# Network forward pass with decayed recurrence, pooling, latent attention and feed-forward blocks

A Trainium2 kernel in raw Bass, and a series of changes to it. Each change is traced through the code, then its result is given.

Sync, GpSimd, scalar, tensor and vector engines each run their own instruction stream over statically placed SBUF buffers and eight PSUM banks. Weights arrive in two `raw` slots, the scalar engine copies them into `whi`, the vector engine subtracts to form `wlo`, and `three` multiplies the parts into a ring of four banks. `groups_done` counts finished groups and `evacuated` counts drained ones, so that `bank_free` can hand a bank back. The seven `LEVELS` build decayed scores in `SD`, the `up` and `project` loops form the feed-forward blocks, and the attention runs four quarters of four heads through `banks[7]`. The order between accesses across engines, and much of the order on one engine, comes from hand-counted semaphores.

## The inputs

The reference program's inputs, by name, type and shape:

~~~text
x: float32 [1, 512, 1024]
lb_param: float32 [1, 512]
w_in: float32 [1, 1024, 3584]
w_out: float32 [1, 1024, 1024]
conv_w: float32 [1, 3, 512]
ffn_w_up: float32 [1, 1024, 5632]
ffn_conv_w: float32 [1, 3, 5632]
ffn_w_down: float32 [1, 2816, 1024]
hgrn_norm_g: float32 [1, 512]
pre_mix_g: float32 [1, 1024]
post_mix_g: float32 [1, 1024]
pre_ffn_g: float32 [1, 1024]
post_ffn_g: float32 [1, 1024]
ffn_pre_norm_2: float32 [2, 1024]
ffn_pre_wg_2: float32 [2, 1024, 2816]
ffn_pre_wu_2: float32 [2, 1024, 2816]
ffn_pre_wd_2: float32 [2, 2816, 1024]
mix_norm_2: float32 [2, 1024]
ffn_post_norm_2: float32 [2, 1024]
ffn_post_wg_2: float32 [2, 1024, 2816]
ffn_post_wu_2: float32 [2, 1024, 2816]
ffn_post_wd_2: float32 [2, 2816, 1024]
pool_w_2: float32 [1, 4, 256, 256]
pool_scale_2: float32 [1, 1024]
kv_in_norm_2: float32 [1024]
w_dkv_2: float32 [1024, 192]
ckv_norm_2: float32 [128]
w_uk_2: float32 [128, 16, 128]
w_uv_2: float32 [128, 16, 128]
q_lora_norm_2: float32 [1, 256]
w_dq_2: float32 [1, 1024, 256]
w_uq_2: float32 [1, 256, 16, 192]
w_o_2: float32 [1, 2048, 1024]
final_norm_2: float32 [1024]
~~~

## The kernel

This version passes the check below. Parts that the changes do not touch are left out, as marked.

~~~python
from contextlib import ExitStack
import concourse.bass as bass
from concourse import mybir
F32 = mybir.dt.float32
F32R = mybir.dt.float32r
BF16 = mybir.dt.bfloat16
U8 = mybir.dt.uint8
ACT = mybir.ActivationFunctionType
ALU = mybir.AluOpType
AX_X = mybir.AxisListType.X
P = 128
T = 512
D = 1024
DT = D // P
FF = 2816
FT = FF // P
TC = T // P
UC = 256
UNIT = DT * UC
HH = 4
NH = 16
NOPE = 128
ROPE = 64
QR = 2
EPS = 1e-6
RING = 4
LEVELS = [1, 2, 4, 8, 16, 32, 64]
QUARTERS = 4
DOWN = [8, 8, 6]
VECTORS = [("pre_mix_g", 8), ("post_mix_g", 8), ("pre_ffn_g", 8), ("post_ffn_g", 8),
# ... lines 31 to 33 left out
COL = {}
# ... lines 35 to 38 left out
NVEC = _at
PHASES = [("x_in", 0, 8), ("w_in", 14, 32), ("levels", 0, 4 * (len(LEVELS) + 1)), ("cross", 0, 8),
# ... lines 41 to 44 left out
UB, GB = {}, {}
# ... lines 46 to 50 left out
UNITS = _u
# ... lines 52 to 55 left out
XG = {n: 8 * j for j, n in enumerate(["w_in", "w_out", "up0", "up1", "pool", "up2", "kv", "up3", "dq", "up4"])}
NORM = {n: j for j, n in enumerate(["pre_mix", "post_mix", "pre_ffn", "post_ffn", "pre0", "mix0", "post0",
# ... lines 58 to 65 left out
def build(nc, A, out):
    ctx = ExitStack()
    with ctx:
        def sb(name, shape, dt=F32, where=ctx):
            return where.enter_context(nc.sbuf_tensor(name, shape, dt))
        def sem(name):
            return ctx.enter_context(nc.semaphore(name))
# ... lines 73 to 76 left out
        R = sb("R", [P, T])
# ... lines 78 to 104 left out
        Q = sb("Q", [P, 2048], F32, hg)
        V = sb("V", [P, TC * 512], F32, hg)
        G = sb("G", [P, 2048], F32, hg)
        GBt = sb("GBt", [P, 2048], F32, hg)
        GC = sb("GC", [P, 2048], F32, hg)
        CH = sb("CH", [P, 2048], F32, hg)
        SD = sb("SD", [P, HH * TC * P], F32, hg)
        SC = sb("SC", [P, HH * 6 * P], F32, hg)
        hg.close()
        yb = ExitStack()
        Y0 = sb("Y0", [P, DT * T], F32, yb)
        rows = sb("rows", [P, 3 * P], F32, yb)
        wide_masks = sb("wide_masks", [P, 8 * P], mybir.dt.int32, yb)
        yb.close()
        pl = ExitStack()
        PW = 16 + T
        PU = sb("PU", [P, DT * PW], F32, pl)
        PA = sb("PA", [P, 2 * PW], F32, pl)
        PB = sb("PB", [P, 2 * PW], F32, pl)
# ... lines 124 to 130 left out
        Z = sb("Z", [P, DT * T], F32, fin)
# ... lines 132 to 138 left out
        KN = sb("KN", [P, 4 * T], F32, at)
        QN = sb("QN", [P, 4 * T], F32, at)
        VV = sb("VV", [P, TC * 512], F32, at)
# ... lines 142 to 150 left out
        PT = sb("PT", [P, 10 * P], F32, at)
        at.close()
        QRr = Prb[:, 0:2 * T]
        def probs(h):
            return work[:, 2 * T:2 * T + 10 * P] if h % 2 == 0 else Prb[:, :]
        banks = [ctx.enter_context(nc.psum_tensor(f"bank{b}", [P, 512], F32)) for b in range(8)]
# ... lines 157 to 192 left out
        decay_vec = sem("decay_vec")
        decay_act = sem("decay_act")
        q_silu = sem("q_silu")
        mixb_part = sem("mixb_part")
        mixb_ready = sem("mixb_ready")
        level_arg = sem("level_arg")
        scores_cleared = sem("scores_cleared")
        masks_ready = sem("masks_ready")
        level_exp = sem("level_exp")
        level_ready = sem("level_ready")
        cross_arg = sem("cross_arg")
        cross_exp = sem("cross_exp")
        cross_ready = sem("cross_ready")
        osq_ready = sem("osq_ready")
# ... lines 207 to 235 left out
        def tile(t, k, n=T):
            return t[:, k * n:(k + 1) * n] if isinstance(k, int) else t[:, bass.ds(k * n, n)]
# ... lines 238 to 240 left out
        def slot(t, n, kt=DT, width=UC):
            return t[:, n * UNIT:n * UNIT + kt * width].rearrange("p (k c) -> p k c", k=kt)
        fk, lb_ = fkb[:, 0:2048], fkb[:, 2048:4096]
        @block.sync
        def _(sp):
# ... lines 246 to 275 left out
            def up(name, wg, wu):
                with sp.Fori(0, FF // UC) as i:
                    for s, w in enumerate((wg, wu)):
                        load(i * 2 + (UB[name] + s), s, [(slot(raw, s), w[:, :, bass.ds(i * UC, UC)])])
            def kp(w):
                return w.rearrange("(k p) c -> p k c", p=P)
# ... lines 282 to 285 left out
            def ffn(n, which, l, unroll=False):
                up(f"up{n}", kp(A[f"ffn_{which}_wg_2"][l]), kp(A[f"ffn_{which}_wu_2"][l]))
                column_blocks(f"down{n}", kp(A[f"ffn_{which}_wd_2"][l]), DOWN, unroll)
            ffn(1, "pre", 0)
            for u in range(2):
                load(UB["pool"] + u, u, [(slot(raw, u, 4), A["pool_w_2"][0, 2 * u:2 * u + 2].rearrange(
                    "g (t p) c -> p (g t) c", p=P))])
            sp.wait_ge(groups_done, GB["pool"])
            sp.dma_start(inv[:, :], A["inv_count"].to_broadcast([P, 4 * T])).then_inc(inv_loaded, 16)
            ffn(2, "post", 0)
# ... lines 296 to 298 left out
            load(UB["kv"] + 1, 1, [(kr[:, :, 0:ROPE], dkv[:, :, P:P + ROPE]),
                                   (kr[:, :, ROPE:P], dkv[:, :, P:P + ROPE])])
            sp.wait_ge(groups_done, GB["kv"])
            sp.dma_start(rope_kv[:, :], A["rope"]).then_inc(rope_kv_loaded, 16)
            ffn(3, "pre", 1)
            dq = kp(A["w_dq_2"][0])
            for u in range(2):
                load(UB["dq"] + u, u, [(slot(raw, u, DT, P), dq[:, :, u * P:(u + 1) * P])])
            sp.wait_ge(groups_done, GB["dq"])
            sp.dma_start(rope_q[:, :], A["rope"]).then_inc(rope_q_loaded, 16)
            uk = A["w_uk_2"].rearrange("r h d -> r (h d)")
# ... lines 310 to 335 left out
        def _(pool):
            nc.gpsimd.memset(ones[:, :], 1.0).then_inc(ones_ready, 1)
            acc_steps = [0]
            squares = [0]
            def sum_squares(name, t, signal, base):
                j = NORM[name]
                if j:
                    pool.wait_ge(sums_ready, j)
                for k in range(DT):
                    pool.wait_ge(signal, base + k + 1)
                    x = tile(t, k)
                    if k == 0:
                        nc.gpsimd.tensor_tensor(acc[:, :], x, x, ALU.mult).then_inc(acc_step, 1)
                    else:
                        pool.wait_ge(acc_step, acc_steps[0])
                        nc.gpsimd.tensor_tensor(sq[:, :], x, x, ALU.mult).then_inc(square_ready, 1)
                        squares[0] += 1
                        pool.wait_ge(square_ready, squares[0])
                        nc.gpsimd.tensor_tensor(acc[:, :], acc[:, :], sq[:, :], ALU.add).then_inc(
                            acc_step if k < DT - 1 else acc_ready, 1)
                    if k < DT - 1:
                        acc_steps[0] += 1
            sum_squares("pre_mix", xT, evacuated, GB["x_in"])
            sum_squares("post_mix", Y0, evacuated, GB["w_out"])
            sum_squares("pre_ffn", xT, resid_ready, 0)
            sum_squares("post_ffn", Y1, evacuated, GB["down0"])
            sum_squares("pre0", xT, resid_ready, DT)
            sum_squares("mix0", xT, evacuated, GB["down1"])
            sum_squares("post0", xT, evacuated, GB["pool"])
            sum_squares("kv_pre1", xT, evacuated, GB["down2"])
            sum_squares("mix1", xT, evacuated, GB["down3"])
            sum_squares("post1", xT, evacuated, GB["w_o"])
            sum_squares("final", xT, evacuated, GB["down4"])
        @block.scalar
        def _(a):
# ... lines 371 to 374 left out
                    v.rearrange("(k p) -> k p", p=P))
                a.dma_start(rows[COL[name]:COL[name] + n, 0:P], v).then_inc(rows_loaded, 16)
            taps = A["ffn_conv_w"].rearrange("a b (k p) -> (a b k) p", p=P)
            a.dma_start(rows[0:88, P:2 * P], taps[0:88]).then_inc(rows_loaded, 16)
            a.dma_start(rows[0:44, 2 * P:3 * P], taps[88:132]).then_inc(rows_loaded, 16)
            for dst, name in ((ident, "ident"), (perm, "perm"), (identb, "identb"), (causal, "causal"),
                              (wide_masks, "masks")):
                a.dma_start(dst[:, :], A[name]).then_inc(consts_loaded, 16)
            def split_hi(n, s, signal=None, value=None):
                a.wait_ge(raw_ready[s], (n - s) * 8 + 16)
                if signal is not None:
                    a.wait_ge(signal, value)
                nc.scalar.activation(whi[:, s * UNIT:(s + 1) * UNIT], raw[:, s * UNIT:(s + 1) * UNIT],
                                     ACT.Copy).then_inc(whi_ready, 1)
            def xg_hi(signal, value, t, gain, k, w=None):
                a.wait_ge(signal, value)
                nc.scalar.activation(tile(xghi, k), tile(t, k), ACT.Copy,
                                     scale=1.0 if gain is None else col(gain, k if w is None else w)
                                     ).then_inc(xghi_ready, 1)
# ... lines 394 to 396 left out
            for k in range(DT):
                xg_hi(evacuated, k + 1, xT, "pre_mix_g", k)
            def root(name):
                a.wait_ge(rstd_part, NORM[name] + 1)
                nc.scalar.activation(R[:, :], R[:, :], ACT.Sqrt).then_inc(root_ready, 1)
            def root_of(t, signal, value):
                a.wait_ge(signal, value)
                nc.scalar.activation(t, t, ACT.Sqrt).then_inc(small_root, 1)
# ... lines 405 to 407 left out
            for n in range(14):
                read = 2 * (n + 1) if n < 10 else 20 + 4 * (n - 9) if n < 12 else 28 + 2 * (n - 11)
                split_hi(n + 2, n % 2, groups_done, g0 + read)
                if n == 3:
                    a.wait_ge(evacuated, g0 + 4)
                    nc.scalar.activation(lb_, fk, ACT.Abs).then_inc(decay_act, 1)
                    a.wait_ge(decay_act, 1)
                    nc.scalar.activation(lb_, lb_, ACT.Exp, scale=-1.0).then_inc(decay_act, 1)
                    a.wait_ge(decay_act, 2)
                    nc.scalar.activation(lb_, lb_, ACT.Ln, bias=1.0).then_inc(decay_act, 1)
                if n == 4:
                    a.wait_ge(decay_vec, 2)
                    nc.scalar.activation(fk, fk, ACT.Exp).then_inc(decay_act, 1)
                    a.wait_ge(evacuated, g0 + 8)
                    nc.scalar.activation(Q[:, :], Q[:, :], ACT.Silu).then_inc(q_silu, 1)
            a.wait_ge(evacuated, g0 + 32)
            nc.scalar.activation(G[:, :], G[:, :], ACT.Silu).then_inc(q_silu, 1)
            for k in range(4):
                a.wait_ge(mixb_ready, k + 1)
                nc.scalar.activation(tile(xghi, 4 + k), tile(GBt, k), ACT.Copy).then_inc(xghi_ready, 1)
            for l in range(len(LEVELS)):
# ... lines 429 to 441 left out
            def project(name, ksplit, gain=None, goff=0, unroll=False):
                nk = len(ksplit)
                for i in steps(a, 2, unroll):
                    for b in range(2):
                        for j in range(nk):
                            s = (b * nk + j) % 2
                            n = i * (2 * nk) + (UB[name] + b * nk + j + 2)
                            if unroll and n >= UNITS:
                                continue
                            if j < nk - 1:
                                split_hi(n, s, parts_used, i * (2 * nk - 2) + (MB[name] + b * (nk - 1) + j + 1))
                            else:
                                split_hi(n, s, groups_done, i * 4 + (GB[name] + 2 * b + 2))
                        if gain:
                            for f in range(2):
                                k = i * 4 + (2 * b + f)
                                xg_hi(evacuated, k + (GB[name] + 1), xT, gain, k, k + goff)
            project("w_out", [8])
            root("post_mix")
            for k in range(DT):
                xg_hi(resid_ready, k + 1, xT, "pre_ffn_g", k)
            def up(m, conv=False):
                name = f"up{m}"
                gb, hb = GB[name], FT * m
                with a.Fori(0, FT // 2) as i:
                    for f in range(2):
                        if conv:
                            a.wait_ge(evacuated, i * 4 + (gb + f + 1))
                            nc.scalar.activation(tile(Tt, f), tile(Ut, f), ACT.Copy,
                                                 scale=cw[:, bass.ds(i * 2 + (2 * 2 * FT + f), 1)]
                                                 ).then_inc(tap_ready, 1)
                    for f in range(2):
                        if conv:
                            a.wait_ge(conv_ready, i * 4 + (f + 1))
                        else:
                            a.wait_ge(evacuated, i * 4 + (gb + f + 1))
                        nc.scalar.activation(tile(Tt, f), tile(Tt, f), ACT.Silu).then_inc(silu_ready, 1)
                    split_hi(i * 2 + (UB[name] + 2), 0, groups_done, i * 4 + (gb + 2))
                    for f in range(2):
                        if conv:
                            a.wait_ge(evacuated, i * 4 + (gb + f + 3))
                            nc.scalar.activation(tile(At, f), tile(Ut, f), ACT.Copy,
                                                 scale=cw[:, bass.ds(i * 2 + (2 * 2 * FT + FT + f), 1)]
                                                 ).then_inc(tap_ready, 1)
                    for f in range(2):
                        a.wait_ge(gated_ready, i * 2 + (hb + f + 1))
                        nc.scalar.activation(tile(ahi, i * 2 + f), tile(At, f), ACT.Copy).then_inc(ahi_ready, 1)
                    split_hi(i * 2 + (UB[name] + 3), 1, groups_done, i * 4 + (gb + 4))
# ... lines 490 to 503 left out
                                     ).then_inc(xghi_ready, 1)
            for u in range(2):
                split_hi(UB["pool"] + u + 2, u, groups_done, GB["pool"] + 4 * (u + 1))
            for k in range(DT):
                a.wait_ge(groups_done, GB["pool"] + DT)
                xg_hi(evacuated, GB["pool"] + k + 1, xT, "ffn_post_norm_2", k)
            root("post0")
            up(2)
            project("down2", DOWN, "kv_in_norm_2")
            root("kv_pre1")
            for u in range(2):
                split_hi(UB["kv"] + u + 2, u, groups_done, GB["kv"] + u + 1)
            root_of(kvt[:, T:2 * T], evacuated, GB["kv"] + 3)
            a.wait_ge(groups_done, GB["kv"] + 2)
            for k in range(DT):
                xg_hi(evacuated, GB["down2"] + k + 1, xT, "ffn_pre_norm_2", k, 8 + k)
            up(3)
            project("down3", DOWN, "mix_norm_2", 8)
            root("mix1")
            for u in range(2):
                split_hi(UB["dq"] + u + 2, u, groups_done, GB["dq"] + u + 1)
            root_of(PT[:, 0:T], evacuated, GB["dq"] + 4)
            for j in range(1 + QR):
                a.wait_ge(latent_ready, j + 1 if j else 1)
                dst = ckhi[:, :] if j == 0 else tile(cqhi, j - 1)
                src = Ut[:, 0:T] if j == 0 else tile(At, j - 1)
                nc.scalar.activation(dst, src, ACT.Copy).then_inc(latent_hi, 1)
            with a.Fori(0, QUARTERS) as q:
                split_hi(q * 2 + (UB["attn"] + 2), 0, groups_done, q * 16 + (GB["attn"] + 12))
                split_hi(q * 2 + (UB["attn"] + 3), 1, groups_done, q * 16 + (GB["attn"] + 14))
                def exps(h):
                    for i in range(TC):
# ... lines 536 to 539 left out
                        nc.scalar.activation(probs(h)[:, off:off + (i + 1) * P], ring[i][:, 0:(i + 1) * P],
                                             ACT.Exp, bias=negmax[:, c:c + 1], scale=float((NOPE + ROPE) ** -0.5),
                                             accum_out=rowsum[:, c:c + 1]).then_inc(exp_ready, 1)
                exps(0)
                for h in range(4):
                    if h < 3:
                        exps(h + 1)
                    a.wait_ge(turned_ready, q * 12 + (3 * h + 1))
                    nc.scalar.activation(PT[:, 0:4 * P], banks[4][:, 0:4 * P], ACT.Copy).then_inc(turned_act, 1)
                    a.wait_ge(turned_ready, q * 12 + (3 * h + 3))
                    nc.scalar.activation(PT[:, 7 * P:10 * P], banks[6][:, 0:3 * P], ACT.Copy).then_inc(turned_act, 1)
                    a.wait_ge(out_ready, q * 4 + (h + 1))
                    nc.scalar.activation(tile(oThi, q * 4 + h), banks[7][:, :], ACT.Copy).then_inc(outhi_ready, 1)
            project("w_o", [8, 8], "ffn_post_norm_2", 8)
            root("post1")
            up(4)
            project("down4", DOWN, unroll=True)
            root("final")
        @block.tensor
        def _(pe):
            def unit_ready(n):
                pe.wait_ge(wlo_ready, n + 1)
            def three(bank, whi_, wlo_, xhi, xlo, first, last):
                nc.tensor.matmul(bank, wlo_, xhi, start=first, stop=False)
                nc.tensor.matmul(bank, whi_, xlo, start=False, stop=False)
                return nc.tensor.matmul(bank, whi_, xhi, start=False, stop=last)
            def bank_free(g):
                pe.wait_ge(evacuated, g - RING + 1)
            def sum_norm(name):
                j = NORM[name]
                pe.wait_ge(acc_ready, j + 1)
                if j:
                    pe.wait_ge(rstd_part, j)
                if j == 0:
                    for c in range(TC):
                        m = nc.tensor.matmul(misc[:, c:c + 1], acc[:, c * P:(c + 1) * P], ones[:, 0:1],
                                             start=True, stop=True)
                    m.then_inc(rcol_sums, 1)
                nc.tensor.matmul(stat[:, :], ones[:, :], acc[:, :], start=True, stop=True).then_inc(sums_ready, 1)
            pe.wait_ge(rows_loaded, 16 * (len(VECTORS) + 2))
            pe.wait_ge(consts_loaded, 16 * 5)
            nc.tensor.transpose(misc[:, 0:NVEC], rows[0:NVEC, 0:P], ident[0:NVEC, 0:NVEC])
            nc.tensor.transpose(misc[:, P:P + 88], rows[0:88, P:2 * P], ident[0:88, 0:88])
# ... lines 583 to 595 left out
            def up_unit(n, s, g, xg, order=range(DT)):
                unit_ready(n)
                w, wl = slot(whi, s), slot(wlo, s)
                for f in range(2):
                    bank_free(g + f)
                    bank = ring[(2 * s + f) % RING][:, :]
                    for pos, k in enumerate(order):
                        if f == 0 and s == 0:
                            pe.wait_ge(xg_ready, XG[xg] + pos + 1)
                        m = three(bank, w[:, k, f * P:(f + 1) * P], wl[:, k, f * P:(f + 1) * P],
                                  tile(xghi, k), tile(xglo, k), pos == 0, pos == DT - 1)
# ... lines 607 to 621 left out
            for s in range(2):
                up_unit(12 + s, s, GB["w_in"] + 28 + 2 * s, "w_in")
            g = GB["levels"]
            for l in range(len(LEVELS) + 1):
                if l == 0:
                    pe.wait_ge(q_silu, 1)
                    pe.wait_ge(decay_act, 4)
                    pe.wait_ge(evacuated, GB["levels"])
                else:
                    pe.wait_ge(level_ready, 2 * l)
                for h in range(HH):
                    bank_free(g)
                    for c in range(TC):
# ... lines 635 to 673 left out
            def project(name, ksplit, hi, lo, ready, base, order=None, unroll=False):
                nk, total = len(ksplit), sum(ksplit)
                order = order or list(range(total))
                for i in steps(pe, 2, unroll):
                    for b in range(2):
                        pos0 = 0
                        for j, kt in enumerate(ksplit):
                            s = (b * nk + j) % 2
                            unit_ready(i * (2 * nk) + (UB[name] + b * nk + j))
                            w, wl = slot(whi, s, kt), slot(wlo, s, kt)
                            for f in range(2):
                                if j == 0:
                                    bank_free(i * 4 + (GB[name] + 2 * b + f))
                                for pos in range(pos0, pos0 + kt):
                                    k = order[pos]
                                    if b == 0 and f == 0:
                                        pe.wait_ge(ready, base + pos + 1)
                                    m = three(ring[2 * b + f][:, :], w[:, k - pos0, f * P:(f + 1) * P],
                                              wl[:, k - pos0, f * P:(f + 1) * P], tile(hi, k), tile(lo, k),
                                              pos == 0, pos == total - 1)
                                if j == nk - 1:
                                    m.then_inc(groups_done, 1)
                            if j < nk - 1:
                                m.then_inc(parts_used, 1)
                            pos0 += kt
            project("w_out", [8], xghi, xglo, xg_ready, XG["w_out"], [4, 5, 6, 7, 0, 1, 2, 3])
            sum_norm("post_mix")
            def ffn(m, norm):
                sum_norm(norm)
                name = f"up{m}"
                with pe.Fori(0, FT // 2) as i:
                    for s in range(2):
                        up_unit(i * 2 + (UB[name] + s), s, i * 4 + (GB[name] + 2 * s), name)
                project(f"down{m}", DOWN, ahi, alo, act_ready, FT * m, unroll=(m == 4))
# ... lines 708 to 711 left out
            for u in range(2):
                unit_ready(UB["pool"] + u)
                w, wl = slot(whi, u, 4), slot(wlo, u, 4)
                for gg in range(2):
                    for f in range(2):
                        g = GB["pool"] + 4 * u + 2 * gg + f
                        bank_free(g)
                        for kt in range(2):
                            k = 2 * (2 * u + gg) + kt
                            pe.wait_ge(xg_ready, XG["pool"] + k + 1)
                            c = slice(f * P, (f + 1) * P)
                            m = three(ring[g % RING][:, :], w[:, 2 * gg + kt, c], wl[:, 2 * gg + kt, c],
# ... lines 724 to 726 left out
            def narrow(name, norm):
                sum_norm(norm)
                for u in range(2):
# ... lines 730 to 732 left out
                    for k in range(DT):
                        pe.wait_ge(xg_ready, XG[name] + k + 1)
                        m = three(ring[u][:, :], w[:, k, :], wl[:, k, :], tile(xghi, k), tile(xglo, k),
                                  k == 0, k == DT - 1)
                    m.then_inc(groups_done, 1)
            narrow("kv", "kv_pre1")
            pe.wait_ge(small_step, 1)
            nc.tensor.matmul(ring[2][:, :], ones[:, :], kvt[:, 0:T], start=True, stop=True).then_inc(groups_done, 1)
            pe.wait_ge(evacuated, GB["kv"] + 2)
            nc.tensor.matmul(ring[3][:, :], perm[:, :], Ut[:, T:2 * T], start=True, stop=True
                             ).then_inc(groups_done, 1)
# ... lines 744 to 753 left out
            nc.tensor.matmul(ring[2][:, :], ones[:, :], PT[:, T:2 * T], start=False, stop=True
                             ).then_inc(groups_done, 2)
            pe.wait_ge(latent_split, 1 + QR)
            scale_w0 = whi[:, 0:UNIT], wlo[:, 0:UNIT]
            w1 = whi[:, UNIT:2 * UNIT], wlo[:, UNIT:2 * UNIT]
            with pe.Fori(0, QUARTERS) as q:
                gb = GB["attn"]
                unit_ready(q * 2 + UB["attn"])
                for n in range(12):
                    bank_free(q * 16 + (gb + n))
                    bank = ring[n % RING][:, :]
                    x = n % 4
                    c = slice(x * P, (x + 1) * P)
# ... lines 767 to 790 left out
                def scores(h):
# ... lines 792 to 794 left out
                    for i in range(TC):
                        if h:
                            pe.wait_ge(exp_ready, q * 16 + (4 * (h - 1) + i + 1))
                        n = (i + 1) * P
                        nc.tensor.matmul(ring[i][:, 0:n], QN[:, h * T + i * P:h * T + (i + 1) * P],
# ... lines 800 to 806 left out
                for h in range(4):
# ... lines 808 to 812 left out
                        for j in range(i + 1):
                            bank, at_ = [(banks[4], i), (banks[5], i - 1), (banks[6], i - 2), (banks[6], 2)][j]
                            m = nc.tensor.transpose(bank[:, at_ * P:(at_ + 1) * P],
                                                    probs(h)[:, (off + j) * P:(off + j + 1) * P], ident[:, :])
                            if i == TC - 1 and j != 2:
                                m.then_inc(turned_ready, 1)
                    if h:
                        pe.wait_ge(outlo_ready, q * 4 + h)
                    seg = 0
                    for j in range(TC):
                        if j == 0:
                            pe.wait_ge(turned_act, q * 8 + (2 * h + 1))
                        elif j == 1:
                            pe.wait_ge(turned_vec, q * 4 + (h + 1))
                        elif j == 2:
                            pe.wait_ge(turned_act, q * 8 + (2 * h + 2))
                        n = (TC - j) * P
                        m = nc.tensor.matmul(banks[7][:, j * P:T], VV[:, j * 512 + h * P:j * 512 + (h + 1) * P],
                                             PT[:, seg:seg + n], start=(j == 0), stop=(j == TC - 1))
                        seg += n
                    m.then_inc(out_ready, 1)
                pe.wait_ge(outlo_ready, q * 4 + 4)
            project("w_o", [8, 8], oThi, oTlo, outlo_ready, 0)
            ffn(4, "post1")
            sum_norm("final")
            g = GB["x_out"]
            for c in range(TC):
                for half in range(2):
# ... lines 841 to 850 left out
        def _(v):
            def split_lo(n, s):
                v.wait_ge(whi_ready, n + 1)
                c = slice(s * UNIT, (s + 1) * UNIT)
                nc.vector.tensor_tensor(wlo[:, c], raw[:, c], whi[:, c].bitcast(F32), ALU.subtract
                                        ).then_inc(wlo_ready, 1)
            def xg_lo(xg, pos, k, t, gain, w=None):
                v.wait_ge(xghi_ready, XG[xg] + pos + 1)
                hi = tile(xghi, k).bitcast(F32)
                if gain is None:
                    ins = nc.vector.tensor_tensor(tile(xglo, k), t, hi, ALU.subtract)
                else:
                    ins = nc.vector.scalar_tensor_tensor(tile(xglo, k), t, col(gain, k if w is None else w), hi,
                                                         ALU.mult, ALU.subtract)
                ins.then_inc(xg_ready, 1)
            def rstd(name):
                j = NORM[name]
                v.wait_ge(sums_ready, j + 1)
                nc.vector.tensor_scalar(R[:, :], stat[:, :], 1.0 / D, EPS, ALU.mult, ALU.add).then_inc(rstd_part, 1)
                v.wait_ge(root_ready, j + 1)
                nc.vector.reciprocal(R[:, :], R[:, :]).then_inc(rstd_ready, 1)
                v.wait_ge(rstd_ready, j + 1)
            v.wait_ge(cols_turned, 1)
            nc.vector.tensor_copy(cols[:, :], misc[:, 0:NVEC]).then_inc(cols_ready, 1)
            nc.vector.tensor_copy(cw[:, 0:88], misc[:, P:P + 88]).then_inc(cols_ready, 1)
            nc.vector.tensor_copy(cw[:, 88:132], misc[:, P + 88:P + 132]).then_inc(cols_ready, 1)
            v.wait_ge(consts_loaded, 16 * 5)
            nc.vector.tensor_copy(masks[:, :], wide_masks[:, :]).then_inc(masks_ready, 1)
            for k in range(DT):
                v.wait_ge(groups_done, k + 1)
                nc.vector.tensor_copy(tile(xT, k), ring[k % RING][:, :]).then_inc(evacuated, 1)
            split_lo(0, 0)
            split_lo(1, 1)
            v.wait_ge(cols_ready, 3)
# ... lines 885 to 899 left out
            def conv_tile(k):
# ... lines 901 to 910 left out
                after_mixb()
                nc.vector.tensor_tensor(b, b, c, ALU.mult).then_inc(mixb_ready, 1)
            for n in range(14):
                s = n % 2
# ... lines 915 to 929 left out
                split_lo(n + 2, s)
                if n == 4:
                    v.wait_ge(decay_act, 3)
                    nc.vector.scalar_tensor_tensor(lb_, fk, 0.0, lb_, ALU.min, ALU.subtract).then_inc(decay_vec, 1)
                    v.wait_ge(decay_vec, 1)
                    nc.vector.tensor_tensor(fk, lb_, fk, ALU.subtract).then_inc(decay_vec, 1)
                    v.wait_ge(decay_vec, 2)
                    v.wait_ge(ones_ready, 1)
                    for c in range(HH * TC):
                        b = lb_[:, c * P:(c + 1) * P]
                        nc.vector.tensor_tensor_scan(b, ones[:, :], b, 0.0, ALU.mult, ALU.add
                                                     ).then_inc(decay_vec, 1)
                if n in (10, 11, 12, 13):
                    v.wait_ge(evacuated, GB["w_in"] + 20)
                    conv_tile(n - 10)
            for k in range(4):
                xg_lo("w_out", k, 4 + k, tile(GBt, k), None)
            v.wait_ge(decay_vec, 2 + HH * TC)
            nc.vector.memset(SD[:, :], 0.0).then_inc(scores_cleared, 1)
            v.wait_ge(scores_cleared, 1)
            v.wait_ge(masks_ready, 1)
            g = GB["levels"]
            mask = masks[:, :].rearrange("p (l t) -> p l t", l=8)
            def take(l, g):
                v.wait_ge(evacuated, g)
                for h in range(HH):
                    v.wait_ge(groups_done, g + 1)
                    nc.vector.copy_predicated(
                        SD[:, h * TC * P:(h + 1) * TC * P].rearrange("p (c t) -> p c t", c=TC),
                        mask[:, l:l + 1, :].to_broadcast([P, TC, P]),
                        ring[h][:, :].rearrange("p (c t) -> p c t", c=TC)).then_inc(evacuated, 1)
                    g += 1
                return g
            for l, hs in enumerate(LEVELS):
                def halves(t):
                    x = t.rearrange("p (n two h) -> p n two h", two=2, h=hs)
                    return x[:, :, 0, :], x[:, :, 1, :]
                bl, br = halves(lb_)
                ref = bl[:, :, hs - 1:hs].to_broadcast([P, 2048 // (2 * hs), hs])
                el, er = halves(CH[:, :])
                kl, _ = halves(fk)
                _, qr = halves(Q[:, :])
                gl, gr = halves(GC[:, :])
                if l == 0:
                    v.wait_ge(mixb_ready, 4)
                else:
                    v.wait_ge(level_ready, 2 * l)
                nc.vector.tensor_tensor(el, ref, bl, ALU.subtract).then_inc(level_arg, 1)
                nc.vector.tensor_tensor(er, br, ref, ALU.subtract).then_inc(level_arg, 1)
                g = take(l, g)
                v.wait_ge(level_exp, l + 1)
                nc.vector.tensor_tensor(gl, el, kl, ALU.mult).then_inc(level_ready, 1)
                nc.vector.tensor_tensor(gr, er, qr, ALU.mult).then_inc(level_ready, 1)
            b3 = lb_.rearrange("p (c t) -> p c t", t=P)
            e3 = CH[:, :].rearrange("p (c t) -> p c t", t=P)
            v.wait_ge(level_ready, 2 * len(LEVELS))
            nc.vector.tensor_tensor(e3, b3[:, :, P - 1:P].to_broadcast([P, HH * TC, P]), b3, ALU.subtract
                                    ).then_inc(cross_arg, 1)
            g = take(len(LEVELS), g)
            v.wait_ge(cross_exp, 1)
            nc.vector.tensor_tensor(GC[:, :], CH[:, :], fk, ALU.mult).then_inc(cross_ready, 1)
            v.wait_ge(cross_exp, 3)
# ... lines 992 to 1029 left out
            def project(name, ksplit, dst, factor=None, xg=None, gain=None, goff=0, unroll=False):
                nk = len(ksplit)
                for i in steps(v, 2, unroll):
                    for b in range(2):
                        def ahead(j):
                            n = i * (2 * nk) + (UB[name] + b * nk + j + 2)
                            if not (unroll and n >= UNITS):
                                split_lo(n, (b * nk + j) % 2)
                        for j in range(nk - 1):
                            ahead(j)
                        for f in range(2):
                            gr = 2 * b + f
                            t = tile(dst, i * 4 + gr)
                            v.wait_ge(groups_done, i * 4 + (GB[name] + gr + 1))
                            if factor is None:
                                ins = nc.vector.tensor_copy(t, ring[gr][:, :])
                            else:
                                ins = nc.vector.scalar_tensor_tensor(t, ring[gr][:, :], factor, t,
                                                                     ALU.mult, ALU.add)
                            ins.then_inc(evacuated, 1)
                        ahead(nk - 1)
                        if xg:
                            for f in range(2):
                                k = i * 4 + (2 * b + f)
                                xg_lo(xg, k, k, tile(dst, k), gain, k + goff)
# ... lines 1055 to 1068 left out
            def up(m, conv=False):
                name = f"up{m}"
                gb, hb = GB[name], FT * m
                with v.Fori(0, FT // 2) as i:
                    def conv_rest(f, half, dst):
                        n = 2 * half + f
                        u = tile(Ut, f)
                        v.wait_ge(tap_ready, i * 4 + (n + 1))
                        for tap, sh, signal in ((1, 1, conv_part), (0, 2, conv_ready)):
                            c = i * 2 + (tap * 2 * FT + half * FT + f)
                            if sh == 2:
                                v.wait_ge(conv_part, i * 4 + (n + 1))
                            nc.vector.scalar_tensor_tensor(dst[:, sh:T], u[:, 0:T - sh], cw[:, bass.ds(c, 1)],
                                                           dst[:, sh:T], ALU.mult, ALU.add).then_inc(signal, 1)
                    for f in range(2):
                        v.wait_ge(groups_done, i * 4 + (gb + f + 1))
                        nc.vector.tensor_tensor(tile(Ut if conv else Tt, f), ring[f][:, :], R[:, :], ALU.mult
                                                ).then_inc(evacuated, 1)
                    if conv:
                        for f in range(2):
                            conv_rest(f, 0, tile(Tt, f))
                    split_lo(i * 2 + (UB[name] + 2), 0)
                    if conv:
                        v.wait_ge(conv_ready, i * 4 + 2)
                    for f in range(2):
                        v.wait_ge(groups_done, i * 4 + (gb + f + 3))
                        nc.vector.tensor_tensor(tile(Ut if conv else At, f), ring[2 + f][:, :], R[:, :], ALU.mult
                                                ).then_inc(evacuated, 1)
                    for f in range(2):
                        if conv:
                            conv_rest(f, 1, tile(At, f))
                            v.wait_ge(conv_ready, i * 4 + (f + 3))
                        else:
                            v.wait_ge(evacuated, i * 4 + (gb + f + 3))
                        v.wait_ge(silu_ready, i * 2 + (hb + f + 1))
                        nc.vector.tensor_tensor(tile(At, f), tile(At, f), tile(Tt, f), ALU.mult
                                                ).then_inc(gated_ready, 1)
                    for f in range(2):
                        v.wait_ge(ahi_ready, i * 2 + (hb + f + 1))
                        nc.vector.tensor_tensor(tile(alo, i * 2 + f), tile(At, f),
                                                tile(ahi, i * 2 + f).bitcast(F32), ALU.subtract
                                                ).then_inc(act_ready, 1)
                    v.wait_ge(act_ready, i * 2 + (hb + 2))
                    split_lo(i * 2 + (UB[name] + 3), 1)
            rstd("pre_ffn")
            up(0, conv=True)
            project("down0", DOWN, Y1)
            rstd("post_ffn")
            add_normed(Y1, "post_ffn_g", DT, "up1", "ffn_pre_norm_2")
# ... lines 1118 to 1129 left out
            for k in range(DT):
                pool_do(nc.vector.scalar_tensor_tensor(PU[:, k * PW + 16:(k + 1) * PW], tile(xT, k),
                                                       col("mix_norm_2", k), R[:, :], ALU.mult, ALU.mult))
            for w in range(4):
                u = PU[:, 2 * w * PW:2 * (w + 1) * PW].rearrange("p (k t) -> p k t", t=PW)
                cur = u
                v.wait_ge(xg_ready, XG["pool"] + 2 * w)
                for step in range(w + 1):
                    dst = (PA, PB)[step % 2][:, :].rearrange("p (k t) -> p k t", t=PW)
                    back = 1 << step
                    v.wait_ge(pool_step, pool_steps[0])
                    pool_do(nc.vector.tensor_tensor(dst[:, :, 16:PW], cur[:, :, 16:PW], cur[:, :, 16 - back:PW - back],
                                                    ALU.add))
# ... lines 1143 to 1151 left out
            for u in range(2):
                for n in range(4):
                    k = 4 * u + n
                    v.wait_ge(groups_done, GB["pool"] + k + 1)
                    nc.vector.scalar_tensor_tensor(tile(xT, k), ring[n][:, :], col("pool_scale_2", k), tile(xT, k),
                                                   ALU.mult, ALU.add).then_inc(evacuated, 1)
# ... lines 1158 to 1223 left out
            with v.Fori(0, QUARTERS) as q:
# ... lines 1225 to 1252 left out
                def normalise(h):
                    c0 = 4 * (h % 2)
                    v.wait_ge(exp_ready, q * 16 + (4 * h + 4))
                    nc.vector.reciprocal(rowinv[:, c0:c0 + 4], rowsum[:, c0:c0 + 4]).then_inc(recip_ready, 1)
                    v.wait_ge(recip_ready, q * 4 + (h + 1))
# ... lines 1258 to 1264 left out
                for h in range(4):
                    if h < 3:
                        maxes(h + 1)
                    v.wait_ge(turned_ready, q * 12 + (3 * h + 2))
                    nc.vector.tensor_copy(PT[:, 4 * P:7 * P], banks[5][:, 0:3 * P]).then_inc(turned_vec, 1)
                    if h < 3:
                        normalise(h + 1)
                    v.wait_ge(outhi_ready, q * 4 + (h + 1))
                    nc.vector.tensor_tensor(tile(oTlo, q * 4 + h), banks[7][:, :],
                                            tile(oThi, q * 4 + h).bitcast(F32), ALU.subtract
                                            ).then_inc(outlo_ready, 1)
            project("w_o", [8, 8], xT, 1.0, "up4", "ffn_post_norm_2", 8)
            rstd("post1")
# ... lines 1278 to 1287 left out
def constants():
# ... lines 1289 to 1302 left out
    rope = np.concatenate([np.tile(np.cos(ang), (4, 1)), np.tile(np.sin(ang), (4, 1))], 1).astype(np.float32)
    count = np.stack([1.0 / np.minimum(np.arange(1, T + 1), w) for w in (2, 4, 8, 16)])
    return {
        "ident": np.eye(P, dtype=np.float32), "perm": perm,
        "identb": np.eye(P).astype(ml_dtypes.bfloat16),
        "causal": np.where(t <= s, 0.0, -1e30).astype(ml_dtypes.bfloat16),
        "masks": np.concatenate([m.astype(np.int32) for m in masks], 1),
        "rope": rope, "inv_count": count.astype(np.float32).reshape(1, 4 * T),
    }
_INS = ["x", "lb_param", "w_in", "w_out", "conv_w", "ffn_w_up", "ffn_conv_w", "ffn_w_down", "hgrn_norm_g",
        "pre_mix_g", "post_mix_g", "pre_ffn_g", "post_ffn_g", "ffn_pre_norm_2", "ffn_pre_wg_2", "ffn_pre_wu_2",
        "ffn_pre_wd_2", "mix_norm_2", "ffn_post_norm_2", "ffn_post_wg_2", "ffn_post_wu_2", "ffn_post_wd_2",
        "pool_w_2", "pool_scale_2", "kv_in_norm_2", "w_dkv_2", "ckv_norm_2", "w_uk_2", "w_uv_2",
        "q_lora_norm_2", "w_dq_2", "w_uq_2", "w_o_2", "final_norm_2"]
def kernel(**inputs):
# ... lines 1318 to 1325 left out
    for name, value in given.items():
        a = _np.ascontiguousarray(value)
        arrays[f"in_{name}_dram"] = a
        args[name] = nc.dram_tensor(f"in_{name}_dram", a.shape, _mybir.dt.from_np(a.dtype),
                                    kind="ExternalInput").ap()
    out = nc.dram_tensor("out_0_dram", (1, T, D), _mybir.dt.float32, kind="ExternalOutput").ap()
# ... lines 1332 to 1335 left out
~~~

## The check

Each version is built for the chip and then run in the instruction-level simulator with its race detector on. The run must end, and the outputs must be finite and agree with the reference within bounds. A version can fail by a data race (a PSUM bank conflict among them), a semaphore race, a deadlock, NaN or inf, wrong values, a read of memory that it has not written, or a refusal by the build. The simulator fills memory that was never written with NaN and refuses most reads of bytes that still belong to an earlier tile.

## Change 1, to the kernel above

~~~diff
--- before.py
+++ after.py
@@ -970,10 +970,6 @@
                 kl, _ = halves(fk)
                 _, qr = halves(Q[:, :])
                 gl, gr = halves(GC[:, :])
-                if l == 0:
-                    v.wait_ge(mixb_ready, 4)
-                else:
-                    v.wait_ge(level_ready, 2 * l)
                 nc.vector.tensor_tensor(el, ref, bl, ALU.subtract).then_inc(level_arg, 1)
                 nc.vector.tensor_tensor(er, br, ref, ALU.subtract).then_inc(level_arg, 1)
                 g = take(l, g)
@@ -982,7 +978,6 @@
                 nc.vector.tensor_tensor(gr, er, qr, ALU.mult).then_inc(level_ready, 1)
             b3 = lb_.rearrange("p (c t) -> p c t", t=P)
             e3 = CH[:, :].rearrange("p (c t) -> p c t", t=P)
-            v.wait_ge(level_ready, 2 * len(LEVELS))
             nc.vector.tensor_tensor(e3, b3[:, :, P - 1:P].to_broadcast([P, HH * TC, P]), b3, ALU.subtract
                                     ).then_inc(cross_arg, 1)
             g = take(len(LEVELS), g)
~~~

The change removes the vector engine's waits on `mixb_ready` and `level_ready` before it writes `el` and `er`, and its wait on `level_ready` before it writes `e3`. Two things are to be checked: whether the writes of `CH` through `el`, `er` and `e3` follow the previous level's `gl` and `gr` multiplies that read it, and whether at level 0 `CH` has no access from `conv_tile` still pending.

At level 0, where `hs` is 1, the `gl` multiply reads the even columns of `CH` through `el`. At level 1, where `hs` is 2, the first subtract writes columns 0 and 1 of every four, so column 0 is in both. Both run on the vector engine, and only the `gr` multiply stands between them, with no wait. `gl` and `gr` raise `level_ready` to 2, but no vector line in front of the level 1 subtract looks at it. `v.wait_ge(level_exp, l + 1)` and the waits in `take` stand before the level 0 multiplies or after the level 1 subtract. Issue order alone separates the read from the overwrite. `e3` has the same gap after the seventh level, later in the program.

Each of the four `conv_tile` calls ends in a multiply that raises `mixb_ready`. The scalar engine waits for 4 before its fourth `tile(GBt, k)` copy, and the vector engine's `xg_lo` at `k` 3 waits for `xghi_ready` 8 + 3 + 1 = 12, which includes that copy. Level 0 is therefore ordered, and the first unordered write of `CH` is level 1's `el`.

Verdict: it fails with a data race.

Result: the version failed with a data race.

~~~text
RaceCondition: Single-core race (core 0)
WRITE(CH) without proper synchronization with prior op READ(CH) which is DVE instruction #122, but this WRITE is only synchronized with DVE instructions through #117.
Prior Instruction I-6931 : DVE TensorTensor wait:S[level_exp]>=1 out=[dt.float32@GC_set:[[2048, 128], [2, 1024]]] in=[dt.float32@CH_set:[[2048, 128], [2, 1024]], dt.float32@fkb_set:[[4096, 128], [2, 1024]]] op=AluOpType.mult  update:S[level_ready]++1
Current Instruction I-6933 : DVE TensorTensor out=[dt.float32@CH_set:[[2048, 128], [4, 512], [1, 2]]] in=[dt.float32@fkb_set+2049:[[4096, 128], [4, 512], [0, 2]], dt.float32@fkb_set+2048:[[4096, 128], [4, 512], [1, 2]]] op=AluOpType.subtract  update:S[level_arg]++1
~~~

## Change 2, to the kernel above

~~~diff
--- before.py
+++ after.py
@@ -114,7 +114,6 @@
         yb = ExitStack()
         Y0 = sb("Y0", [P, DT * T], F32, yb)
         rows = sb("rows", [P, 3 * P], F32, yb)
-        wide_masks = sb("wide_masks", [P, 8 * P], mybir.dt.int32, yb)
         yb.close()
         pl = ExitStack()
         PW = 16 + T
@@ -197,7 +196,6 @@
         mixb_ready = sem("mixb_ready")
         level_arg = sem("level_arg")
         scores_cleared = sem("scores_cleared")
-        masks_ready = sem("masks_ready")
         level_exp = sem("level_exp")
         level_ready = sem("level_ready")
         cross_arg = sem("cross_arg")
@@ -378,7 +376,7 @@
             a.dma_start(rows[0:88, P:2 * P], taps[0:88]).then_inc(rows_loaded, 16)
             a.dma_start(rows[0:44, 2 * P:3 * P], taps[88:132]).then_inc(rows_loaded, 16)
             for dst, name in ((ident, "ident"), (perm, "perm"), (identb, "identb"), (causal, "causal"),
-                              (wide_masks, "masks")):
+                              (masks, "masks")):
                 a.dma_start(dst[:, :], A[name]).then_inc(consts_loaded, 16)
             def split_hi(n, s, signal=None, value=None):
                 a.wait_ge(raw_ready[s], (n - s) * 8 + 16)
@@ -757,6 +755,7 @@
             scale_w0 = whi[:, 0:UNIT], wlo[:, 0:UNIT]
             w1 = whi[:, UNIT:2 * UNIT], wlo[:, UNIT:2 * UNIT]
             with pe.Fori(0, QUARTERS) as q:
+                pe.wait_ge(exp_ready, q * 16)
                 gb = GB["attn"]
                 unit_ready(q * 2 + UB["attn"])
                 for n in range(12):
@@ -831,7 +830,6 @@
                                              PT[:, seg:seg + n], start=(j == 0), stop=(j == TC - 1))
                         seg += n
                     m.then_inc(out_ready, 1)
-                pe.wait_ge(outlo_ready, q * 4 + 4)
             project("w_o", [8, 8], oThi, oTlo, outlo_ready, 0)
             ffn(4, "post1")
             sum_norm("final")
@@ -874,8 +872,6 @@
             nc.vector.tensor_copy(cols[:, :], misc[:, 0:NVEC]).then_inc(cols_ready, 1)
             nc.vector.tensor_copy(cw[:, 0:88], misc[:, P:P + 88]).then_inc(cols_ready, 1)
             nc.vector.tensor_copy(cw[:, 88:132], misc[:, P + 88:P + 132]).then_inc(cols_ready, 1)
-            v.wait_ge(consts_loaded, 16 * 5)
-            nc.vector.tensor_copy(masks[:, :], wide_masks[:, :]).then_inc(masks_ready, 1)
             for k in range(DT):
                 v.wait_ge(groups_done, k + 1)
                 nc.vector.tensor_copy(tile(xT, k), ring[k % RING][:, :]).then_inc(evacuated, 1)
@@ -947,7 +943,6 @@
             v.wait_ge(decay_vec, 2 + HH * TC)
             nc.vector.memset(SD[:, :], 0.0).then_inc(scores_cleared, 1)
             v.wait_ge(scores_cleared, 1)
-            v.wait_ge(masks_ready, 1)
             g = GB["levels"]
             mask = masks[:, :].rearrange("p (l t) -> p l t", l=8)
             def take(l, g):
@@ -1080,6 +1075,9 @@
                                 v.wait_ge(conv_part, i * 4 + (n + 1))
                             nc.vector.scalar_tensor_tensor(dst[:, sh:T], u[:, 0:T - sh], cw[:, bass.ds(c, 1)],
                                                            dst[:, sh:T], ALU.mult, ALU.add).then_inc(signal, 1)
+                    v.wait_ge(gated_ready, i * 2 + hb)
+                    if conv:
+                        v.wait_ge(conv_ready, i * 4)
                     for f in range(2):
                         v.wait_ge(groups_done, i * 4 + (gb + f + 1))
                         nc.vector.tensor_tensor(tile(Ut if conv else Tt, f), ring[f][:, :], R[:, :], ALU.mult
@@ -1088,6 +1086,7 @@
                         for f in range(2):
                             conv_rest(f, 0, tile(Tt, f))
                     split_lo(i * 2 + (UB[name] + 2), 0)
+                    v.wait_ge(act_ready, i * 2 + hb)
                     if conv:
                         v.wait_ge(conv_ready, i * 4 + 2)
                     for f in range(2):
@@ -1108,7 +1107,6 @@
                         nc.vector.tensor_tensor(tile(alo, i * 2 + f), tile(At, f),
                                                 tile(ahi, i * 2 + f).bitcast(F32), ALU.subtract
                                                 ).then_inc(act_ready, 1)
-                    v.wait_ge(act_ready, i * 2 + (hb + 2))
                     split_lo(i * 2 + (UB[name] + 3), 1)
             rstd("pre_ffn")
             up(0, conv=True)
@@ -1306,7 +1304,7 @@
         "ident": np.eye(P, dtype=np.float32), "perm": perm,
         "identb": np.eye(P).astype(ml_dtypes.bfloat16),
         "causal": np.where(t <= s, 0.0, -1e30).astype(ml_dtypes.bfloat16),
-        "masks": np.concatenate([m.astype(np.int32) for m in masks], 1),
+        "masks": np.concatenate([m.astype(np.uint8) for m in masks], 1),
         "rope": rope, "inv_count": count.astype(np.float32).reshape(1, 4 * T),
     }
 _INS = ["x", "lb_param", "w_in", "w_out", "conv_w", "ffn_w_up", "ffn_conv_w", "ffn_w_down", "hgrn_norm_g",
~~~

The change loads `masks` directly as bytes, drops `wide_masks` and `masks_ready`, and replaces or moves waits in the attention loop and in the vector engine's `up`. Two things are to be checked: whether `masks` has landed before `copy_predicated` in `take` reads it, and whether a quarter's first matmul into `banks[7]` follows the vector engine's last `oTlo` read of that bank in the quarter before.

Five DMAs, for `ident`, `perm`, `identb`, `causal` and `masks`, add 16 each to `consts_loaded`, so 80 means all five have landed. The tensor engine keeps `pe.wait_ge(consts_loaded, 16 * 5)` ahead of its first transpose, and so ahead of every increment of `groups_done`. `take` runs `v.wait_ge(groups_done, g + 1)` before each `copy_predicated`, so `masks` is in place.

In quarter `q` the tensor engine passes `bank_free(q * 16 + (gb + n))` for `n` 0 to 11 before it touches `banks[7]`. At 11 this asks for `evacuated` of `q * 16 + gb + 8`, which takes in eight groups of quarter `q` itself. The vector engine drains those in trip `q`, behind the `oTlo` subtract of `h` 3 in trip `q - 1`, and the Trainium skill's PSUM page gives VectorE a strict FIFO queue. The old read is therefore over.

The new `exp_ready` wait asks for 16 exponentials per earlier quarter, four heads of four, which the scalar engine supplies. In `up`, `act_ready` at `i * 2 + hb` is the removed line's count, now ahead of the rewrite of `At`; the added `gated_ready` and `conv_ready` waits stand ahead of the rewrites of `Tt` and `Ut`, for counts that the trips before have raised.

Verdict: it passes the check.

Result: the version passed the check.

## Change 3, on top of change 2

~~~diff
--- before.py
+++ after.py
@@ -815,8 +815,7 @@
                                                     probs(h)[:, (off + j) * P:(off + j + 1) * P], ident[:, :])
                             if i == TC - 1 and j != 2:
                                 m.then_inc(turned_ready, 1)
-                    if h:
-                        pe.wait_ge(outlo_ready, q * 4 + h)
+                    pe.wait_ge(outlo_ready, q * 4 + h)
                     seg = 0
                     for j in range(TC):
                         if j == 0:
@@ -946,7 +945,6 @@
             g = GB["levels"]
             mask = masks[:, :].rearrange("p (l t) -> p l t", l=8)
             def take(l, g):
-                v.wait_ge(evacuated, g)
                 for h in range(HH):
                     v.wait_ge(groups_done, g + 1)
                     nc.vector.copy_predicated(
~~~

The change makes the tensor engine's wait on `outlo_ready` apply at every `h`, 0 included, and removes the wait on `evacuated` at the head of `take`. Two things are to be checked: whether each `copy_predicated` into `SD` lands after the previous level's write to the same columns, and whether the wait for `q * 4 + h` at `h` 0 can be met and protects `banks[7]`.

`SD` has 2048 columns, and each `copy_predicated` in `take` writes the 512 that belong to its `h`, so only successive levels meet on the same columns. From level 1 on, `v.wait_ge(level_ready, 2 * l)` stands before the subtracts that precede `take(l, g)`. Count `2 * l` needs the `gl` and `gr` multiplies of level `l - 1`, which follow that level's `take` on the strict FIFO vector queue. The last `take` has `v.wait_ge(level_ready, 2 * len(LEVELS))`, a count of 14, in front of it. Level 0 follows the memset through `scores_cleared`. Every pair of writes is ordered without the `evacuated` wait.

`outlo_ready` gains one per head, four per quarter. At `h` 0 the wait is for `4 * q`: zero in the first quarter, and afterwards the `oTlo` subtract of the previous quarter's `h` 3. That subtract needs `turned_ready`, and `outhi_ready` by way of `out_ready`; the tensor engine raised the first and the last in the previous trip, before it arrives here. No circle forms, and the first matmul into `banks[7]` directly follows the last read of that bank.

Verdict: it passes the check.

Result: the version passed the check.
